# A change to a kernel

A Trainium2 kernel in Tile for eight cores. Each change is traced through the code before it is run; then its result is given, and at the end why.

## The inputs

From the reference program:

~~~python
D_MODEL = 1024
BATCH = 1
SEQ = 512
DEPTH = 1
CHUNK = 64
N_MIXERS = 2
N_GDN_LAYERS = (DEPTH + N_MIXERS - 1) // N_MIXERS
N_SB_LAYERS = DEPTH // N_MIXERS
GDN_HEAD_DIM = 128
GDN_QK_HEADS = D_MODEL // GDN_HEAD_DIM
GDN_V_HEADS = 2 * GDN_QK_HEADS
GDN_KEY_DIM = GDN_QK_HEADS * GDN_HEAD_DIM
GDN_VAL_DIM = GDN_V_HEADS * GDN_HEAD_DIM
GDN_CONV_DIM = 2 * GDN_KEY_DIM + GDN_VAL_DIM
GDN_IN_DIM = GDN_CONV_DIM + GDN_VAL_DIM + 2 * GDN_V_HEADS
CONV_WIDTH = 4
SB_HEAD_DIM = 64
SB_HEADS = D_MODEL // SB_HEAD_DIM
Q_BLOCK = 128
FFN_HIDDEN = -(-(8 * D_MODEL) // (3 * 256)) * 256
EPS = 1e-6
kernel_name = "hybrid_gdn_stickbreaking_trunk"
_drawn_inputs = setup_float32
def setup_float32(seed: int = 0) -> dict:
    key = jax.random.key(0)
    ks = jax.random.split(key, 20)
    nrm = jax.random.normal
    f32 = jnp.float32
    x = nrm(ks[0], (BATCH, SEQ, D_MODEL), f32)
    gdn_w_in = nrm(ks[1], (N_GDN_LAYERS, D_MODEL, GDN_IN_DIM), f32) * D_MODEL ** -0.5
    gdn_conv_w = nrm(ks[2], (N_GDN_LAYERS, GDN_CONV_DIM, CONV_WIDTH), f32) * CONV_WIDTH ** -0.5
    gdn_a_log = jnp.log(jax.random.uniform(ks[3], (N_GDN_LAYERS, GDN_V_HEADS), f32, 1.0, 16.0))
    dt = jnp.exp(jax.random.uniform(ks[4], (N_GDN_LAYERS, GDN_V_HEADS), f32,
                                    math.log(1e-3), math.log(1e-1)))
    gdn_dt_bias = dt + jnp.log(-jnp.expm1(-dt))
    gdn_norm_w = 1.0 + 0.02 * nrm(ks[5], (N_GDN_LAYERS, GDN_HEAD_DIM), f32)
    gdn_w_out = nrm(ks[6], (N_GDN_LAYERS, GDN_VAL_DIM, D_MODEL), f32) * GDN_VAL_DIM ** -0.5
    sb_w_qkv = nrm(ks[7], (N_SB_LAYERS, D_MODEL, 3 * D_MODEL), f32) * D_MODEL ** -0.5
    sb_w_o = nrm(ks[8], (N_SB_LAYERS, D_MODEL, D_MODEL), f32) * D_MODEL ** -0.5
    mix_norm_w = 1.0 + 0.02 * nrm(ks[9], (DEPTH, D_MODEL), f32)
    ffn_norm_w = 1.0 + 0.02 * nrm(ks[10], (DEPTH, D_MODEL), f32)
    ffn_w_gate = nrm(ks[11], (DEPTH, D_MODEL, FFN_HIDDEN), f32) * D_MODEL ** -0.5
    ffn_w_up = nrm(ks[12], (DEPTH, D_MODEL, FFN_HIDDEN), f32) * D_MODEL ** -0.5
    ffn_w_down = nrm(ks[13], (DEPTH, FFN_HIDDEN, D_MODEL), f32) * FFN_HIDDEN ** -0.5
    final_norm_w = 1.0 + 0.02 * nrm(ks[14], (D_MODEL,), f32)
    return {"x": x, "gdn_w_in": gdn_w_in, "gdn_conv_w": gdn_conv_w, "gdn_a_log": gdn_a_log,
            "gdn_dt_bias": gdn_dt_bias, "gdn_norm_w": gdn_norm_w, "gdn_w_out": gdn_w_out,
            "sb_w_qkv": sb_w_qkv, "sb_w_o": sb_w_o, "mix_norm_w": mix_norm_w,
            "ffn_norm_w": ffn_norm_w, "ffn_w_gate": ffn_w_gate, "ffn_w_up": ffn_w_up,
            "ffn_w_down": ffn_w_down, "final_norm_w": final_norm_w}
def setup_float32(seed=0):
    import zlib
    import numpy as np
    out = dict(_drawn_inputs(seed))
    spreads = {}
    factors = {'gdn_norm_w': 4.45, 'mix_norm_w': 2.993, 'ffn_norm_w': 4.415, 'final_norm_w': 2.871}
    for name, (base, spread) in spreads.items():
        noise = np.random.default_rng([zlib.crc32(name.encode()), seed]).standard_normal(out[name].shape)
        drawn = base * np.exp(spread * noise) if base else spread * noise
        out[name] = __import__('jax').numpy.asarray(drawn.astype(out[name].dtype))
    for name, factor in factors.items():
        out[name] = (out[name] * factor).astype(out[name].dtype)
    return out
def setup_inputs():
    return {k: jnp.asarray(v).astype(jnp.bfloat16) for k, v in setup_float32(0).items()}
~~~

## The kernel

This version passes the check below.

~~~python
from concourse import mybir, masks
import concourse.bass as bass
from concourse.kernels.custom_comms import mesh
AF = mybir.ActivationFunctionType
ALU = mybir.AluOpType
BF = mybir.dt.bfloat16
F32 = mybir.dt.float32
G8 = [list(range(8))]
EPS = 1e-6
def input_shard_spec():
    return {
        "ffn_w_gate": (None, None, "hbm"),
        "ffn_w_up": (None, None, "hbm"),
        "ffn_w_down": (None, "hbm", None),
    }
def bc(ap, axis, n):
    a = ap.unsqueeze(axis)
    shp = list(a.shape)
    shp[axis] = n
    return a.broadcast_to(shp)
def kernel(tc, ins, outs):
    nc = tc.nc
    V, S, P, T = nc.vector, nc.scalar, nc.gpsimd, nc.tensor
    x = ins["x"][0]
    w_in = ins["gdn_w_in"][0].rearrange("(k p) n -> p k n", p=128)
    with tc.sbuf_pool(name="sb", bufs=1) as sb, tc.psum_pool(name="ps", bufs=8) as pp:
        def tl(shape, dt, name, tag=None):
            if tag:
                return sb.tile(shape, dt, name=name, tag=tag)
            return sb.tile(shape, dt, name=name)
        def bank(name, dt=F32, shape=None, tag="t"):
            return pp.tile(shape or [128, 512], dt, name=name, tag=tag, bufs={"t": 4, "f": 3, "s": 1}[tag])
        xt = [tl([128, 1024], BF, f"xt{n}", f"xt{n}") for n in range(4)]
        nrm = tl([17, 128], BF, "nrm")
        mxn = tl([8, 128], BF, "mxn")
        for n in range(4):
            nc.sync.dma_start(xt[n][:], x[n * 128 : (n + 1) * 128, :])
        nc.scalar.dma_start(mxn[:], ins["mix_norm_w"][0].rearrange("(k p) -> k p", p=128))
        pid = nc.sync.partition_id()
        wk = tl([128, 8, 128], BF, "wk", "wk")
        wq = tl([128, 8, 128], BF, "wq", "wq")
        wv = tl([128, 8, 256], BF, "wv", "wv")
        wz = tl([128, 8, 256], BF, "wz", "wz")
        wba = tl([128, 8, 4], BF, "wba")
        cw = tl([128, 4, 4], BF, "cw")
        dt_b = tl([128, 2], BF, "dt_b")
        al_b = tl([128, 2], BF, "al_b")
        cv = ins["gdn_conv_w"][0]
        nc.sync.dma_start(wk[:], w_in[:, :, bass.ds(pid * 128 + 1024, 128)])
        nc.sync.dma_start(cw[:, 1, :], cv[bass.ds(pid * 128 + 1024, 128), :])
        nc.sync.dma_start(wba[:, :, 0:2], w_in[:, :, bass.ds(pid * 2 + 6144, 2)])
        nc.sync.dma_start(wba[:, :, 2:4], w_in[:, :, bass.ds(pid * 2 + 6160, 2)])
        nc.sync.dma_start(dt_b[:], ins["gdn_dt_bias"][0:1, bass.ds(pid * 2, 2)].partition_broadcast(128))
        nc.sync.dma_start(al_b[:], ins["gdn_a_log"][0:1, bass.ds(pid * 2, 2)].partition_broadcast(128))
        nc.sync.dma_start(cw[:, 2:4, :], cv[bass.ds(pid * 256 + 2048, 256), :].rearrange("(v p) j -> p v j", p=128))
        nc.sync.dma_start(cw[:, 0, :], cv[bass.ds(pid * 128, 128), :])
        nc.sync.dma_start(wv[:], w_in[:, :, bass.ds(pid * 256 + 2048, 256)])
        nc.sync.dma_start(wq[:], w_in[:, :, bass.ds(pid * 128, 128)])
        nc.sync.dma_start(wz[:], w_in[:, :, bass.ds(pid * 256 + 4096, 256)])
        nc.sync.dma_start(nrm[0:8, :], ins["ffn_norm_w"][0].rearrange("(k p) -> k p", p=128))
        nc.sync.dma_start(nrm[8:16, :], ins["final_norm_w"].rearrange("(k p) -> k p", p=128))
        nc.sync.dma_start(nrm[16:17, :], ins["gdn_norm_w"][0:1, :])
        xo = tl([64, 1024], BF, "xo")
        nc.sync.dma_start(xo[:], x[bass.ds(pid * 64, 64), :])
        wo = tl([128, 16, 1024], BF, "wo")
        for i in range(4):
            nc.sync.dma_start(wo[:, 4 * i : 4 * i + 4, :], ins["gdn_w_out"][0, 512 * i : 512 * i + 512, :].rearrange("(k p) n -> p k n", p=128))
        wgr = ins["ffn_w_gate"][0].rearrange("(k p) n -> p k n", p=128)
        wur = ins["ffn_w_up"][0].rearrange("(k p) n -> p k n", p=128)
        wdr = ins["ffn_w_down"][0].rearrange("(i p) n -> p i n", p=128)
        G = [(0, 4), (4, 8), (8, 11)]
        wg = [tl([128, 8, 128 * (b - a)], BF, f"wg{i}") for i, (a, b) in enumerate(G)]
        wu = [tl([128, 8, 128 * (b - a)], BF, f"wu{i}") for i, (a, b) in enumerate(G)]
        wd = {}
        for i, (a, b) in enumerate(G):
            nc.sync.dma_start(wg[i][:], wgr[:, :, 128 * a : 128 * b])
            nc.sync.dma_start(wu[i][:], wur[:, :, 128 * a : 128 * b])
        def loadd(i, n, tag):
            t = tl([128, n, 1024], BF, f"wd{i}", tag)
            for j in range(n):
                wd[i + j] = t[:, j]
            nc.sync.dma_start(t[:], wdr[:, i : i + n, :])
        HS = [slice(0, 64), slice(64, 128)]
        E = mybir.EngineType
        v42 = lambda t: t.rearrange("p (n h) -> p n h", h=2)
        idb = tl([128, 128], BF, "idb")
        mhalf = tl([128, 8], F32, "mhalf")
        Ub = tl([128, 128], BF, "Ub")
        BDb = tl([128, 128], BF, "BDb")
        Lb = tl([128, 128], BF, "Lb")
        halfb = tl([128, 2, 128], BF, "halfb")
        mi = tl([128, 64], BF, "mi")
        ms = tl([128, 64], BF, "ms")
        U64 = tl([128, 64], BF, "U64")
        L64 = tl([128, 64], BF, "L64")
        ones = tl([128, 128], BF, "ones")
        warm = tl([128, 512], BF, "warm")
        nw = tl([128, 28], F32, "nw")
        hT = tl([128, 8, 512], BF, "hT", "big0")
        ssx = tl([128, 4], F32, "ssx")
        rx = tl([128, 4], F32, "rx")
        dg = tl([128, 4, 4, 128], BF, "dg", "dg")
        pj = tl([128, 4, 515], BF, "pj", "pj")
        rb = tl([128, 512], F32, "rb", "rb")
        psm = bank("psm", tag="s")
        pba = psm[:, 0:16].rearrange("p (n c) -> p n c", c=4)
        pst = psm[:, 32:64]
        def mkdg(eng, g):
            eng.tensor_tensor(dg[:, g], bc(idb[:], 1, 4), bc(cw[:, g, :], 2, 128), ALU.mult)
        def proj(gi, w, tag="f"):
            p = bank("pproj", tag=tag)
            for k in range(8):
                T.matmul(p[:], w[:, k, :], hT[:, k, :], start=(k == 0), stop=(k == 7))
            V.tensor_tensor(pj[:, gi, 3:515], p[:], rb[:], ALU.mult)
        def dummy(n):
            for _ in range(n):
                T.matmul(pwarm[:], warm[:, 0:128], warm[:], start=True, stop=True)
        b16 = tl([128, 128], BF, "b16")
        b32 = tl([128, 128], BF, "b32")
        def blockdiag(b, n):
            nb_ = 128 // n
            P.memset(b[:], 1.0)
            v = b[:].rearrange("p (a f) -> p a f", f=n)
            P.affine_select(out=v, in_=v, compare_op=ALU.is_ge, fill=0.0, base=0, pattern=[[-n, nb_], [0, n]], channel_multiplier=1)
            P.affine_select(out=v, in_=v, compare_op=ALU.is_ge, fill=0.0, base=n - 1, pattern=[[n, nb_], [0, n]], channel_multiplier=-1)
        with tc.manual_schedule(engines={E.PE, E.Activation, E.DVE, E.Pool}):
            S.preload_act_table_set("natural_log_exp_and_others")
            tpair = T.partition_id() // 2
            rxh = tl([128, 4], BF, "rxh")
            rxl = tl([128, 4], BF, "rxl")
            pwarm = bank("pwarm", tag="f")
            V.memset(warm[:], 0.0)
            V.memset(pj[:, :, 0:3], 0.0)
            vpair = V.partition_id() // 2
            spair = S.partition_id() // 2
            masks.make_identity(nc, idb[:])
            P.memset(mhalf[:], -0.5)
            P.memset(Ub[:], 1.0)
            P.affine_select(out=Ub[:], in_=Ub[:], compare_op=ALU.is_ge, fill=0.0, base=0, pattern=[[1, 128]], channel_multiplier=-1)
            P.memset(Ub[0:64, 64:128], 0.0)
            P.memset(BDb[:], 0.0)
            P.memset(BDb[0:64, 0:64], 1.0)
            P.memset(BDb[64:128, 64:128], 1.0)
            P.memset(ones[:], 1.0)
            dummy(5)
            pnw = bank("pnw", BF, [128, 28], "f")
            pt = {}
            for hf in range(2):
                for kk in range(2):
                    pt[hf, kk] = bank(f"pt{hf}{kk}", BF, [128, 4, 256])
            def xtr(n):
                for k in range(8):
                    T.transpose(pt[n // 2, k // 4][:, k % 4, (n % 2) * 128 : (n % 2) * 128 + 128], xt[n][:, k * 128 : (k + 1) * 128], idb[:])
            def xsq(n):
                junk = sb.tile([128, 1024], BF, name="junk", bufs=1)
                S.activation(junk[:], xt[n][:], AF.Square, scale=1.0 / 32, accum_out=ssx[:, n : n + 1])
            def xr(a, b):
                P.tensor_scalar(ssx[:, a:b], ssx[:, a:b], EPS, None, ALU.add)
                P.tensor_tensor(rx[:, a:b], ssx[:, a:b], mhalf[:, a:b], ALU.pow)
            def xev(eng, hf, k):
                cs = slice(hf * 256, hf * 256 + 256)
                src = pt[hf, k // 4][:, k % 4, :]
                if eng is S:
                    S.activation(hT[:, k, cs], src, AF.Copy, scale=nw[:, 20 + k : 21 + k])
                else:
                    V.tensor_scalar(hT[:, k, cs], src, nw[:, 20 + k : 21 + k], None, ALU.mult)
            xtr(0)
            T.transpose(pnw[:, 20:28], mxn[:], idb[0:8, 0:8])
            junk0 = tl([128, 1024], BF, "junk0", "QT")
            V.scalar_tensor_tensor(junk0[:], xt[0][:], 1.0 / 1024, xt[0][:], ALU.mult, ALU.mult, accum_out=ssx[:, 0:1])
            V.tensor_copy(nw[:, 20:28], pnw[:, 20:28])
            xtr(1)
            P.tensor_tensor(Lb[:], BDb[:], Ub[:], ALU.subtract)
            P.memset(mi[:], 0.0)
            P.memset(ms[:], 0.0)
            for hs in HS:
                P.affine_select(out=ms[hs], in_=ms[hs], compare_op=ALU.is_gt, fill=-30000.0, base=0, pattern=[[-1, 64]], channel_multiplier=1)
            for k in range(8):
                xev(V, 0, k)
            xsq(1)
            xtr(2)
            xtr(3)
            xsq(2)
            for hs in HS:
                P.affine_select(out=mi[hs], in_=mi[hs], compare_op=ALU.is_ge, fill=-30000.0, base=0, pattern=[[1, 64]], channel_multiplier=-1)
            blockdiag(b16, 16)
            blockdiag(b32, 32)
            xr(0, 3)
            for k in range(4):
                xev(V, 1, k)
            xsq(3)
            xr(3, 4)
            for hs in HS:
                P.tensor_copy(L64[hs], Lb[hs, hs])
            for k in range(4, 8):
                xev(S, 1, k)
            V.tensor_copy(rxh[:], rx[:])
            V.tensor_tensor(rxl[:], rx[:], rxh[:], ALU.subtract)
            mkdg(V, 1)
            for hs in HS:
                P.tensor_copy(U64[hs], Ub[hs, hs])
            P.memset(halfb[:], 0.0)
            P.memset(halfb[0:64, 0, :], 1.0)
            P.memset(halfb[64:128, 1, :], 1.0)
            dummy(3)
            pk_ = bank("pprojk", tag="f")
            prb = bank("prb", tag="f")
            def kproj(hf, ks):
                cs = slice(hf * 256, hf * 256 + 256)
                for k in ks:
                    T.matmul(pk_[:, cs], wk[:, k, :], hT[:, k, cs], start=(k == 0), stop=(k == 7))
            def baproj(hf):
                for n in (2 * hf, 2 * hf + 1):
                    for k in range(8):
                        T.matmul(pba[:, n, :], hT[:, k, n * 128 : (n + 1) * 128], wba[:, k, :], start=(k == 0), stop=(k == 7))
            def rbmm(ns):
                for n in ns:
                    T.matmul(prb[:, n * 128 : (n + 1) * 128], rxh[:, n : n + 1].broadcast_to([128, 128]), idb[:], start=True, stop=False)
                    T.matmul(prb[:, n * 128 : (n + 1) * 128], rxl[:, n : n + 1].broadcast_to([128, 128]), idb[:], start=False, stop=True)
            kproj(0, range(8))
            baproj(0)
            kproj(1, range(4))
            rbmm((0, 1, 2, 3))
            kproj(1, range(4, 8))
            baproj(1)
            pEs = bank("pEs", F32, [128, 8, 64])
            pEi = bank("pEi", F32, [128, 8, 64])
            T.matmul(pEs[:], idb[:], bc(ms[:], 1, 8), start=True, stop=False)
            T.matmul(pEi[:], idb[:], bc(mi[:], 1, 8), start=True, stop=False)
            u = tl([128, 2, 4, 2], F32, "u")
            V.tensor_tensor(u[:, 0], pba[:, :, 2:4], bc(rx[:], 2, 2), ALU.mult)
            V.scalar_tensor_tensor(u[:, 1], pba[:, :, 0:2], -1.0, bc(rx[:], 2, 2), ALU.mult, ALU.mult)
            V.tensor_tensor(u[:, 0], u[:, 0], bc(dt_b[:], 1, 4), ALU.add)
            uf = u[:].rearrange("p a n h -> p (a n h)")
            ua = tl([128, 16], F32, "ua")
            V.scalar_tensor_tensor(ua[:], uf, -1.0, uf, ALU.mult, ALU.max)
            for hf in range(2):
                cs = slice(hf * 256, hf * 256 + 256)
                S.activation(rb[:, cs], prb[:, cs], AF.Copy)
                V.tensor_tensor(pj[:, 1, 3 + hf * 256 : 259 + hf * 256], pk_[:, cs], rb[:, cs], ALU.mult)
            eA = tl([128, 2], F32, "eA")
            S.activation(eA[:], al_b[:], AF.Exp)
            S.activation(ua[:], ua[:], AF.Exp, scale=-1.0)
            S.activation(ua[:], ua[:], AF.Ln, bias=1.0)
            S.preload_act_table_set("exp_and_others")
            sp = tl([128, 16], F32, "sp")
            V.scalar_tensor_tensor(sp[:], uf, 0.0, ua[:], ALU.max, ALU.add)
            g = tl([128, 8], F32, "g")
            gb = tl([128, 8], BF, "gb")
            gl = tl([128, 8], BF, "gl")
            lb = tl([128, 2, 8], BF, "lb")
            V.scalar_tensor_tensor(v42(gb[:]), v42(sp[:, 0:8]), -1.0, bc(eA[:], 1, 4), ALU.mult, ALU.mult)
            gL = tl([128, 8, 64], BF, "gL", "BT")
            gU = tl([128, 8, 64], BF, "gU", "W2")
            st = tl([128, 7, 8], F32, "st")
            V.tensor_scalar(st[:, 5], sp[:, 8:16], -1.0, None, ALU.mult)
            V.tensor_scalar(lb[:, 0], sp[:, 8:16], -1.0, None, ALU.mult)
            V.tensor_tensor(lb[:, 1], st[:, 5], lb[:, 0], ALU.subtract)
            V.tensor_tensor(gL[:], bc(L64[:], 1, 8), bc(gb[:], 2, 64), ALU.mult)
            P.tensor_tensor(gU[:], bc(U64[:], 1, 8), bc(gb[:], 2, 64), ALU.mult)
            V.scalar_tensor_tensor(v42(g[:]), v42(sp[:, 0:8]), -1.0, bc(eA[:], 1, 4), ALU.mult, ALU.mult)
            V.tensor_tensor(gl[:], g[:], gb[:], ALU.subtract)
            mkdg(P, 2)
            mkdg(P, 3)
            id64 = tl([128, 64], BF, "id64")
            m16 = tl([128, 64], BF, "m16")
            m32 = tl([128, 64], BF, "m32")
            m64 = tl([128, 64], BF, "m64")
            mplus = tl([128, 4], F32, "mplus")
            P.memset(mplus[:], 0.5)
            for hs in HS:
                P.tensor_copy(m16[hs], b16[hs, hs])
                P.tensor_copy(id64[hs], idb[hs, hs])
                P.tensor_tensor(m32[hs], b32[hs, hs], b16[hs, hs], ALU.subtract)
                P.tensor_tensor(m64[hs], ones[hs, hs], b32[hs, hs], ALU.subtract)
            mkdg(P, 0)
            pck = bank("pck")
            kth = tl([128, 512], F32, "kth", "W1")
            kT = tl([128, 512], BF, "kT", "kT")
            sqk = tl([128, 512], BF, "sqk")
            c0, c1 = slice(0, 256), slice(256, 512)
            bv = [bank("pv0"), None]
            def vproj(h, ks):
                for k in ks:
                    T.matmul(bv[h][:], wv[:, k, 128 * h : 128 * h + 128], hT[:, k, :], start=(k == 0), stop=(k == 7))
            for hf in range(2):
                cs = slice(hf * 256, hf * 256 + 256)
                for j in range(4):
                    T.matmul(pck[:, cs], dg[:, 1, j, :], pj[:, 1, hf * 256 + j : hf * 256 + j + 256], start=(j == 0), stop=(j == 3))
            for i in range(2):
                T.matmul(pEs[:], idb[:], bc(lb[:, i], 2, 64), start=False, stop=False)
            vproj(0, range(0, 2))
            T.matmul(pEs[:], Ub[:], gL[:], start=False, stop=True)
            vproj(0, range(2, 5))
            for i, lh in enumerate((Ub[:], BDb[:], halfb[:, 0, :], halfb[:, 1, :])):
                T.matmul(pst[:, 8 * i : 8 * i + 8], lh, gb[:], start=True, stop=False)
                T.matmul(pst[:, 8 * i : 8 * i + 8], lh, gl[:], start=False, stop=True)
            T.matmul(pEi[:], Lb[:], gU[:], start=False, stop=True)
            vproj(0, range(5, 8))
            ex = tl([128, 7, 8], F32, "ex")
            Es = tl([128, 8, 64], BF, "Es", "Es")
            pKK = bank("pKK", F32, [128, 4, 64], "f")
            psk = psm[:, 96:100]
            rk2 = tl([128, 4], F32, "rk2")
            rk = tl([128, 4], F32, "rk")
            Ns = [tl([128, 4, 64], BF, f"N{i}") for i in range(2)]
            S.activation(kth[:, c0], pck[:, c0], AF.Tanh, scale=0.5)
            S.activation(kth[:, c1], pck[:, c1], AF.Tanh, scale=0.5)
            S.activation(Es[:], pEs[:], AF.Exp)
            V.scalar_tensor_tensor(kT[:, c0], kth[:, c0], 1.0, pck[:, c0], ALU.add, ALU.mult)
            V.scalar_tensor_tensor(kT[:, c1], kth[:, c1], 1.0, pck[:, c1], ALU.add, ALU.mult)
            V.tensor_tensor(sqk[:, c0], kT[:, c0], kT[:, c0], ALU.mult)
            V.tensor_copy(st[:, 0:4, :].rearrange("p a b -> p (a b)"), pst[:, 0:32])
            V.tensor_tensor(st[:, 6], st[:, 0], st[:, 5], ALU.add)
            V.tensor_tensor(st[:, 4], st[:, 1], st[:, 0], ALU.subtract)
            S.activation(sqk[:, c1], kT[:, c1], AF.Square)
            for n in range(4):
                for c in range(2):
                    ks = kT[:, n * 128 + c * 64 : n * 128 + c * 64 + 64]
                    T.matmul(pKK[HS[c], n, :], ks, ks, start=True, stop=True)
            for n in range(4):
                T.matmul(psk[:, n : n + 1], sqk[:, n * 128 : (n + 1) * 128], ones[:, 0:1], start=True, stop=True)
            pkr = bank("pkr", BF, [128, 4, 128])
            for n in range(4):
                T.transpose(pkr[:, n, :], kT[:, n * 128 : (n + 1) * 128], idb[:])
            bv[1] = bank("pv1", tag="f")
            vproj(1, range(0, 5))
            Esv = Es[:].rearrange("p (n h) j -> p n h j", h=2)
            V.tensor_scalar(rk2[:], psk[:], -1.0, -4 * EPS, ALU.mult, ALU.add)
            V.reciprocal(rk2[:], rk2[:])
            def mkN(i):
                for n in (2 * i, 2 * i + 1):
                    V.scalar_tensor_tensor(Ns[i][:, 2 * (n % 2) : 2 * (n % 2) + 2, :], bc(pKK[:, n, :], 1, 2), rk2[:, n : n + 1], Esv[:, n], ALU.mult, ALU.mult)
            mkN(0)
            mkN(1)
            V.tensor_tensor(pj[:, 2, 3:515], bv[0][:], rb[:], ALU.mult)
            Ei = tl([128, 4, 2, 64], BF, "Ei")
            kr = tl([128, 4, 128], BF, "kr")
            exb = tl([128, 7, 8], BF, "exb")
            nbg = tl([128, 8], BF, "nbg")
            S.activation(kr[:], pkr[:], AF.Copy)
            S.activation(Ei[:].rearrange("p n h j -> p (n h) j"), pEi[:], AF.Exp)
            S.activation(ex[:].rearrange("p a b -> p (a b)"), st[:].rearrange("p a b -> p (a b)"), AF.Exp)
            S.preload_act_table_set("silu_and_others")
            V.tensor_copy(exb[:].rearrange("p a b -> p (a b)"), ex[:].rearrange("p a b -> p (a b)"))
            V.tensor_tensor(v42(nbg[:]), v42(ex[:, 6]), bc(rk2[:], 2, 2), ALU.mult)
            P.tensor_scalar(rk[:], rk2[:], -1.0, None, ALU.mult)
            P.tensor_tensor(rk[:], rk[:], mplus[:], ALU.pow)
            kbn = tl([128, 8, 128], BF, "kbn", "kbn")
            P.tensor_tensor(kbn[:].rearrange("p (n h) d -> p n h d", h=2), bc(kr[:], 2, 2), bc(v42(nbg[:]), 3, 128), ALU.mult)
            dE = tl([128, 8, 64], BF, "dE")
            P.tensor_tensor(dE[:], bc(id64[:], 1, 8), bc(exb[:, 0], 2, 64), ALU.mult)
            def mm(out, lhsT, rhs, start=True, stop=True):
                for m in range(4):
                    for c in range(2):
                        T.matmul(out[HS[c], m, :], lhsT[HS[c], m, :], rhs[HS[c], m, :], start=start, stop=(start or m == 3))
            def pb(name, dt=F32):
                return bank(name, dt, [128, 4, 64])
            D = [dict(N=Ns[i]) for i in range(2)]
            kd = tl([128, 8, 128], BF, "kd", "kd")
            def tstep(name, f, eng, add=None):
                def run():
                    ps_ = []
                    for i in range(2):
                        p = pb("p" + name)
                        f(p, D[i])
                        ps_.append(p)
                    for i in range(2):
                        t = tl([128, 4, 64], BF, f"{name}_{i}")
                        if add == "I":
                            V.tensor_tensor(t[:], ps_[i][:], bc(id64[:], 1, 4), ALU.add)
                        elif add:
                            V.tensor_tensor(t[:], ps_[i][:], D[i][add][:], ALU.add)
                        elif eng[i] == "S":
                            S.activation(t[:], ps_[i][:], AF.Copy)
                        else:
                            V.tensor_copy(t[:], ps_[i][:])
                        D[i][name] = t
                return run
            def first():
                ps_ = []
                for i in range(2):
                    d = D[i]
                    pNT = pb("pNT", BF)
                    ps_.append(pNT)
                    for m in range(4):
                        for c in range(2):
                            T.transpose(pNT[HS[c], m, :], Ns[i][HS[c], m, :], idb[HS[c], HS[c]])
                    for nm in ("N16", "T1", "N16T", "NT", "B32T", "B64T"):
                        d[nm] = tl([128, 4, 64], BF, f"{nm}_{i}")
                    V.tensor_tensor(d["N16"][:], Ns[i][:], bc(m16[:], 1, 4), ALU.mult)
                    V.tensor_tensor(d["N16T"][:], pNT[:], bc(m16[:], 1, 4), ALU.mult)
                for i in range(2):
                    S.activation(D[i]["NT"][:], ps_[i][:], AF.Copy)
                for i in range(2):
                    d = D[i]
                    V.tensor_tensor(d["T1"][:], d["N16"][:], bc(id64[:], 1, 4), ALU.add)
                for i in range(2):
                    P.tensor_tensor(D[i]["B32T"][:], D[i]["NT"][:], bc(m32[:], 1, 4), ALU.mult)
            def pool3():
                for i in range(2):
                    P.tensor_tensor(D[i]["B64T"][:], D[i]["NT"][:], bc(m64[:], 1, 4), ALU.mult)
            def e_q():
                V.tensor_tensor(pj[:, 0, 3:515], bq[0][:], rb[:], ALU.mult)
            bq = []
            def u_q(ks):
                def f():
                    if not bq:
                        bq.append(bank("pq", tag="f"))
                    for k in ks:
                        T.matmul(bq[0][:], wq[:, k, :], hT[:, k, :], start=(k == 0), stop=(k == 7))
                return f
            def e_kd(m):
                S.activation(kd[:, m, :], kr[:, m // 2, :], AF.Copy, scale=ex[:, 4, m : m + 1])
            W1 = tl([128, 8, 128], BF, "W1", "W1")
            W2 = tl([128, 8, 64], BF, "W2", "W2")
            GT = tl([128, 8, 128], BF, "GT", "GT")
            BT = tl([128, 8, 64], BF, "BT", "BT")
            def mmw(p, lhsT, rhs, i, start=True):
                for m in range(4):
                    for c in range(2):
                        T.matmul(p[HS[c], m, :], lhsT[HS[c], m, :], rhs[HS[c], 4 * i + m, :], start=start, stop=(start or m == 3))
            def w1(i):
                p = bank("pW1", F32, [128, 4, 128])
                mmw(p, D[i]["T5"], kd, i)
                S.activation(W1[:, 4 * i : 4 * i + 2, :], p[:, 0:2], AF.Copy)
                V.tensor_copy(W1[:, 4 * i + 2 : 4 * i + 4, :], p[:, 2:4])
            def w2(i):
                p = pb("pW2")
                mmw(p, D[i]["T5"], ATf, i)
                S.activation(W2[:, 4 * i : 4 * i + 4, :], p[:], AF.Copy)
            def gt(i):
                p = bank("pGT", F32, [128, 4, 128])
                T.matmul(p[:], idb[:], W1[:, 4 * i : 4 * i + 4, :], start=True, stop=False)
                mmw(p, D[i]["X2"], W1, i, start=False)
                S.activation(GT[:, 4 * i : 4 * i + 2, :], p[:, 0:2], AF.Copy)
                V.tensor_copy(GT[:, 4 * i + 2 : 4 * i + 4, :], p[:, 2:4])
            def bt(i):
                p = pb("pBT")
                mmw(p, D[i]["X2"], W2, i)
                V.tensor_tensor(BT[:, 4 * i : 4 * i + 4, :], p[:], W2[:, 4 * i : 4 * i + 4, :], ALU.add)
            crit = [
                first,
                tstep("P2", lambda p, d: mm(p, d["N16T"], d["N16"]), "VS"),
                tstep("P2T", lambda p, d: mm(p, d["N16"], d["N16T"]), "SV"),
                tstep("P4", lambda p, d: mm(p, d["P2T"], d["P2"]), "VS"),
                tstep("P4T", lambda p, d: mm(p, d["P2"], d["P2T"]), "SV"),
                tstep("T2", lambda p, d: mm(p, d["P2T"], d["T1"]), "V", "T1"),
                tstep("P8T", lambda p, d: mm(p, d["P4"], d["P4T"]), "V", "I"),
                tstep("T3", lambda p, d: mm(p, d["P4T"], d["T2"]), "V", "T2"),
                tstep("T4", lambda p, d: mm(p, d["P8T"], d["T3"]), "VS"),
                tstep("T4T", lambda p, d: mm(p, d["T3"], d["P8T"]), "SV"),
                tstep("X", lambda p, d: mm(p, d["B32T"], d["T4"]), "VS"),
                tstep("T5", lambda p, d: mm(p, d["T4T"], d["X"]), "V", "T4"),
                tstep("X2", lambda p, d: mm(p, d["B64T"], d["T5"]), "VS"),
            ]
            qT = tl([128, 512], BF, "qT", "qT")
            qr = tl([128, 4, 128], BF, "qr")
            AT = tl([128, 4, 2, 64], BF, "AT")
            ATf = AT[:].rearrange("p n h j -> p (n h) j")
            sqq = tl([128, 512], BF, "sqq")
            s2 = tl([128, 4], F32, "s2")
            sq = tl([128, 4], F32, "sq")
            vsc = tl([128, 8], BF, "vsc")
            vh = tl([128, 4, 2, 128], BF, "vh", "vh")
            vb = tl([128, 8, 128], BF, "vb", "vb")
            sz = tl([128, 4, 256], BF, "sz", "sz")
            B = {}
            def u_qconv():
                B["pcq"] = p = bank("pcq", tag="f")
                for j in range(4):
                    T.matmul(p[:], dg[:, 0, j, :], pj[:, 0, j : j + 512], start=(j == 0), stop=(j == 3))
            def e_qconv():
                S.activation(qT[:], B["pcq"][:], AF.Silu)
                P.tensor_tensor(sqq[:], qT[:], qT[:], ALU.mult)
            def u_qk():
                B["pQK"] = p = bank("pQK", F32, [128, 4, 64], "f")
                for n in range(4):
                    for c in range(2):
                        cs = slice(n * 128 + c * 64, n * 128 + c * 64 + 64)
                        T.matmul(p[HS[c], n, :], kT[:, cs], qT[:, cs], start=True, stop=True)
                B["pqr"] = p = bank("pqr", BF, [128, 4, 128], "f")
                for n in range(4):
                    T.transpose(p[:, n, :], qT[:, n * 128 : (n + 1) * 128], idb[:])
            qk_s = tl([128, 4, 64], BF, "qk_s")
            def e_qk():
                S.activation(qk_s[:], B["pQK"][:], AF.Copy)
                S.activation(qr[:], B["pqr"][:], AF.Copy)
                V.tensor_tensor(AT[:], bc(qk_s[:], 2, 2), Ei[:], ALU.mult)
            def u_psq():
                for n in range(4):
                    T.matmul(psm[:, 128 + n : 129 + n], sqq[:, n * 128 : (n + 1) * 128], ones[:, 0:1], start=True, stop=True)
            def e_psq():
                V.tensor_scalar(s2[:], psm[:, 128:132], EPS, 16384.0, ALU.add, ALU.mult)
                V.reciprocal(s2[:], s2[:])
                V.tensor_scalar(sq[:], s2[:], 128.0, None, ALU.mult)
                P.tensor_tensor(sq[:], sq[:], mplus[:], ALU.pow)
            def e_v1():
                V.tensor_tensor(pj[:, 3, 3:515], bv[1][:], rb[:], ALU.mult)
            def u_v1(ks):
                def f():
                    if bv[1] is None:
                        bv[1] = bank("pv1", tag="f")
                    vproj(1, ks)
                return f
            def u_vconv(half):
                def f():
                    B["pvc", half] = p = bank("pvc", F32, [128, 2, 2, 128], "f")
                    for h in range(2):
                        for n2 in range(2):
                            n = half * 2 + n2
                            for j in range(4):
                                T.matmul(p[:, n2, h, :], pj[:, 2 + h, n * 128 + j : n * 128 + j + 128], dg[:, 2 + h, j, :], start=(j == 0), stop=(j == 3))
                return f
            def e_vconv(half):
                if half == 0:
                    V.tensor_tensor(v42(vsc[:]), v42(ex[:, 5]), bc(rk[:], 2, 2), ALU.mult)
                S.activation(vh[:, half * 2 : half * 2 + 2], B["pvc", half][:], AF.Silu)
                ms_ = slice(4 * half, 4 * half + 4)
                P.tensor_tensor(vb[:, ms_], vh[:, half * 2 : half * 2 + 2].rearrange("p n h d -> p (n h) d"), bc(vsc[:, ms_], 2, 128), ALU.mult)
            def u_z(n, part):
                def f():
                    if part == 0:
                        B["pz", n] = bank("pz", F32, [128, 256], "f")
                    for k in range(4 * part, 4 * part + 4):
                        T.matmul(B["pz", n][:], hT[:, k, n * 128 : (n + 1) * 128], wz[:, k, :], start=(k == 0), stop=(k == 7))
                return f
            def e_z(n):
                e_za(n)
                e_zb(n)
            def e_za(n):
                S.activation(sz[:, n, :], B["pz", n][:], AF.Silu, scale=rx[:, n : n + 1])
            def e_zb(n):
                P.tensor_tensor(sz[:, n, :], sz[:, n, :], sq[:, n : n + 1].broadcast_to([128, 256]), ALU.mult)
            nop = lambda: None
            def u_nw():
                pnw = B["pnw"] = bank("pnw2", BF, [128, 28], "f")
                T.transpose(pnw[:, 0:17], nrm[:], idb[0:17, 0:17])
            def seq(*fs):
                def f():
                    for g_ in fs:
                        g_()
                return f
            kds = lambda *ms_: (lambda: [e_kd(m) for m in ms_])
            fill = [
                (u_v1(range(5, 8)), nop),
                (u_q(range(0, 3)), e_v1),
                (u_q(range(3, 6)), pool3),
                (u_q(range(6, 8)), nop),
                (u_vconv(0), seq(e_q, kds(0, 1))),
                (nop, lambda: e_vconv(0)),
                (u_vconv(1), kds(2, 3)),
                (nop, lambda: e_vconv(1)),
                (u_qconv, seq(e_qconv, kds(4, 5))),
                (nop, nop),
                (u_qk, seq(e_qk, kds(6, 7))),
                (u_z(0, 0), nop),
                (u_z(0, 1), nop),
            ]
            pend = nop
            for c_, (uu, ee) in zip(crit, fill):
                c_()
                pend()
                uu()
                pend = ee
            pend()
            for i in range(4):
                loadd(i, 1, f"xt{i}")
            for i, tg_ in enumerate(("wv", "dg", "pj")):
                loadd(4 + 2 * i, 2, tg_)
            loadd(10, 1, "wk")
            QT = tl([128, 2, 8, 64], BF, "QT", "QT")
            MT = tl([128, 2, 8, 128], BF, "MT", "MT")
            def op_M(i, c, eng):
                p = bank("pMT", F32, [128, 4, 128])
                for m in range(4):
                    T.matmul(p[:, m, :], kbn[HS[c], 4 * i + m, :], GT[HS[c], 4 * i + m, :], start=True, stop=True)
                o_ = MT[:, c, 4 * i : 4 * i + 4, :]
                if eng is V:
                    V.tensor_copy(o_, p[:])
                else:
                    S.activation(o_, p[:], AF.Copy)
            def op_Q(i, c):
                p = bank("pQT", F32, [128, 4, 64], "f")
                for m in range(4):
                    mm_ = 4 * i + m
                    T.matmul(p[:, m, :], qr[HS[c], mm_ // 2, :], dE[HS[c], mm_, :], start=True, stop=False)
                    T.matmul(p[:, m, :], kbn[HS[c], mm_, :], BT[HS[c], mm_, :], start=False, stop=True)
                S.activation(QT[:, c, 4 * i : 4 * i + 4, :], p[:], AF.Copy)
            Ss = [None, None]
            hist = []
            og = tl([128, 8, 128], BF, "og", "og")
            oT = tl([128, 2, 512], BF, "oT")
            oss = tl([128, 8], F32, "oss")
            orr = tl([128, 8], F32, "orr")
            GV = {}
            def op_GV(ch):
                if ch > 6:
                    return
                n, c = ch // 2, ch % 2
                GV[ch] = p = bank("pGV", F32, [128, 2, 128])
                for h in range(2):
                    T.matmul(p[:, h, :], GT[HS[c], 2 * n + h, :], vb[HS[c], 2 * n + h, :], start=(h == 0), stop=(ch == 0 and h == 1))
            def chain(ch):
                n, c = ch // 2, ch % 2
                hist.append(list(Ss))
                if ch == 7:
                    return
                p = GV[ch]
                if ch > 0:
                    for h in range(2):
                        T.matmul(p[:, h, :], MT[:, c, 2 * n + h, :], Ss[h][:], start=False, stop=(h == 1))
                for h in range(2):
                    m = 2 * n + h
                    Sn = sb.tile([128, 128], BF, name=f"S{h}_{ch}")
                    if ch > 0:
                        V.scalar_tensor_tensor(Sn[:], Ss[h][:], ex[:, 2 + c, m : m + 1], p[:, h, :], ALU.mult, ALU.add)
                    else:
                        V.tensor_copy(Sn[:], p[:, h, :])
                    Ss[h] = Sn
                if ch >= 1:
                    op_GV(ch + 2)
            def outmm(n):
                B["po", n] = po = bank("po", F32, [128, 2, 128], "f" if n < 1 else "t")
                for h in range(2):
                    for c in range(2):
                        T.matmul(po[HS[c], h, :], BT[HS[c], 2 * n + h, :], vb[HS[c], 2 * n + h, :], start=(h == 0), stop=(n == 0 and c == 0 and h == 1))
                for c in range(2):
                    if n == 0 and c == 0:
                        continue
                    for h in range(2):
                        T.matmul(po[HS[c], h, :], QT[:, c, 2 * n + h, :], hist[2 * n + c][h][:], start=False, stop=(h == 1))
            def outa(n):
                po = B["po", n]
                for h in range(2):
                    m = 2 * n + h
                    jk = sb.tile([128, 128], BF, name="jk", bufs=2)
                    S.activation(jk[:], po[:, h, :], AF.Square, accum_out=oss[:, m : m + 1])
                ms2 = slice(2 * n, 2 * n + 2)
                V.tensor_scalar(orr[:, ms2], oss[:, ms2], s2[:, n : n + 1], EPS, ALU.mult, ALU.add)
                P.tensor_tensor(orr[:, ms2], orr[:, ms2], mhalf[:, 0:2], ALU.pow)
            def outb(n):
                po = B["po", n]
                for h in range(2):
                    m = 2 * n + h
                    V.scalar_tensor_tensor(og[:, m, :], po[:, h, :], orr[:, m : m + 1], sz[:, n, h * 128 : h * 128 + 128], ALU.mult, ALU.mult)
            def outc(n):
                p = bank("poT", BF, [128, 2, 128])
                for h in range(2):
                    T.transpose(p[:, h, :], og[:, 2 * n + h, :], idb[:])
                S.activation(oT[:, :, n * 128 : (n + 1) * 128], p[:], AF.Copy, scale=nw[:, 16:17])
            z = lambda n, part: u_z(n, part)()
            def dummy2(n):
                for _ in range(n):
                    T.matmul(B["pw2"][:], warm[:, 0:128], warm[:], start=True, stop=True)
            w1(0)
            w1(1)
            w2(0)
            e_za(0)
            w2(1)
            z(1, 0)
            gt(0)
            u_psq()
            z(1, 1)
            bt(0)
            op_GV(0)
            op_GV(1)
            op_M(0, 1, V)
            chain(0)
            op_M(0, 0, S)
            gt(1)
            e_psq()
            e_zb(0)
            z(2, 0)
            op_GV(2)
            e_za(1)
            e_zb(1)
            chain(1)
            u_nw()
            V.tensor_copy(nw[:, 0:17], B["pnw"][:, 0:17])
            op_M(1, 0, S)
            z(2, 1)
            chain(2)
            e_z(2)
            bt(1)
            op_Q(0, 1)
            op_M(1, 1, S)
            z(3, 0)
            chain(3)
            op_Q(0, 0)
            z(3, 1)
            chain(4)
            e_z(3)
            outmm(0)
            outa(0)
            op_Q(1, 0)
            chain(5)
            outmm(1)
            op_Q(1, 1)
            chain(6)
            outa(1)
            outmm(2)
            outb(0)
            chain(7)
            outmm(3)
            B["pw2"] = bank("pwarm2", tag="f")
            dummy2(2)
            outa(2)
            outb(1)
            outa(3)
            outc(0)
            outc(1)
            outb(2)
            dummy2(1)
            outc(2)
            outb(3)
            outc(3)
            dummy2(7)
            yb = [tl([128, 2, 512], BF, f"yb_{j}", ("kd", "kbn", "QT", "GT")[j]) for j in range(4)]
            for j in range(4):
                P.memset(yb[j][:], 0.0)
            S.preload_act_table_set("sqrt_and_others")
        oA = tl([128, 8, 2, 64], BF, "oA")
        mesh.tile_mesh_alltoall_device(tc, oA[:], oT[:], "R p h (S t) -> S p R h t", replica_groups=G8)
        epsb = tl([128, 1], F32, "epsb")
        P.memset(epsb[:], EPS)
        with tc.manual_schedule(engines={E.PE, E.Activation, E.DVE}):
            pxo = bank("pxo", BF, [128, 8, 64], "f")
            for k in range(8):
                T.transpose(pxo[:, k, :], xo[:, k * 128 : (k + 1) * 128], idb[0:64, 0:64])
            xoT = tl([128, 8, 64], BF, "xoT")
            S.activation(xoT[:], pxo[:], AF.Copy)
            x1 = tl([128, 8, 64], F32, "x1")
            x2 = tl([128, 8, 64], F32, "x2")
            sqx = tl([128, 8, 64], BF, "sqx")
            sqy = tl([128, 8, 64], BF, "sqy")
            rr = tl([128, 64], F32, "rr")
            rA = tl([128, 8, 64], F32, "rA", "wq")
            h2 = [tl([128, 2, 64], BF, f"h2_{j}") for j in range(4)]
            h2A = [tl([128, 8, 2, 64], BF, f"h2A_{j}", ("og", "W1", None, None)[j]) for j in range(4)]
            pn = bank("pn", F32, [128, 64], "s")
            def normmm(j):
                for c in (2 * j, 2 * j + 1):
                    T.matmul(pn[:], ones[:], sqx[:, c, :], start=(c == 0), stop=(c == 7))
            for j in range(4):
                js = slice(2 * j, 2 * j + 2)
                px1 = bank("px1", F32, [128, 2, 64])
                for c in range(2):
                    cc_ = 2 * j + c
                    for r in range(8):
                        for h in range(2):
                            T.matmul(px1[:, c, :], wo[:, 2 * r + h, cc_ * 128 : (cc_ + 1) * 128], oA[:, r, h, :], start=(r == 0 and h == 0), stop=(r == 7 and h == 1))
                if j:
                    normmm(j - 1)
                V.tensor_tensor(x1[:, js], px1[:], xoT[:, js], ALU.add)
                V.tensor_tensor(h2[j][:], x1[:, js], bc(nw[:, 2 * j : 2 * j + 2], 2, 64), ALU.mult)
                S.activation(sqx[:, js], x1[:, js], AF.Square)
            normmm(3)
            S.activation(rr[:], pn[:], AF.Sqrt, scale=1.0 / 1024, bias=epsb[:, 0:1])
            V.reciprocal(rr[:], rr[:])
            S.preload_act_table_set("silu_and_others")
        with tc.collective(replica_groups=G8, shared_outs=[t[:] for t in h2A] + [rA[:]], sems=5) as cc:
            incs = []
            for j in range(4):
                incs.append(cc.remote_dma_broadcast_einops(h2A[j][:], h2[j][:], remote_sem=cc.sems[j], repeat="R p c t -> S p R c t"))
            incs.append(cc.remote_dma_broadcast_einops(rA[:], rr[:], remote_sem=cc.sems[4], repeat="R p t -> S p R t"))
            for j in range(4):
                cc.wait_inc(cc.sems[j], incs[j], acquire=[h2A[j][:]])
            cc.wait_inc(cc.sems[4], incs[4], acquire=[rA[:]])
        act = [tl([128, b - a, 128], BF, f"act{i}", ("kT", "qT", "Es")[i]) for i, (a, b) in enumerate(G)]
        yA = [tl([128, 8, 2, 64], BF, f"yA_{j}", ("vh", "vb", "sz", "rb")[j]) for j in range(4)]
        rP = tl([128, 128], F32, "rP")
        rbf = tl([128, 128], BF, "rbf")
        with tc.manual_schedule(engines={E.PE, E.Activation, E.DVE}):
            pgu = {}
            for gi in range(3):
                for kind in "gu":
                    pgu[gi, kind] = bank("pgu", F32, [128, 4, 128], "t" if gi < 2 else "f")
            def gmm(gi, kind, ks):
                lo, hi = G[gi]
                w = (wg if kind == "g" else wu)[gi]
                for a in range(hi - lo):
                    for k in ks:
                        T.matmul(pgu[gi, kind][:, a, :].rearrange("p (r t) -> p r t", t=64), w[:, k, a * 128 : a * 128 + 128], h2A[k // 2][:, bass.ds(tpair * 2, 2), k % 2, :], start=(k == 0 and a == 0), stop=(k == 7 and a == hi - lo - 1))
            V.tensor_copy(rP[:].rearrange("p (r t) -> p r t", t=64), rA[:, bass.ds(vpair * 2, 2)])
            V.tensor_copy(rbf[:], rP[:])
            for gi in range(3):
                for kind in "gu":
                    gmm(gi, kind, (0, 1))
            srs = {}
            def gate(gi):
                n = G[gi][1] - G[gi][0]
                gmm(gi, "g", range(2, 8))
                tg = tl([128, 4, 128], F32, "tg", "MT")
                sg = sb.tile([128, 4, 128], BF, name="sg", bufs=1)
                srs[gi] = sb.tile([128, 4, 128], BF, name="sr", bufs=2)
                V.tensor_tensor(tg[:, 0:n], pgu[gi, "g"][:, 0:n], bc(rP[:], 1, n), ALU.mult)
                S.activation(sg[:, 0:n], tg[:, 0:n], AF.Silu)
                V.tensor_tensor(srs[gi][:, 0:n], sg[:, 0:n], bc(rbf[:], 1, n), ALU.mult)
            def up(gi):
                n = G[gi][1] - G[gi][0]
                gmm(gi, "u", range(2, 8))
                V.tensor_tensor(act[gi][:], pgu[gi, "u"][:, 0:n], srs[gi][:, 0:n], ALU.mult)
            gate(0)
            up(0)
            gate(1)
            gate(2)
            S.preload_act_table_set("sqrt_and_others")
            up(1)
            up(2)
            py = {}
            def down(j, gs):
                if j not in py:
                    py[j] = bank("py", F32, [128, 2, 128])
                for c in range(2):
                    cs = slice((2 * j + c) * 128, (2 * j + c) * 128 + 128)
                    for gi in gs:
                        for i in range(*G[gi]):
                            T.matmul(py[j][:, c, :], wd[i][:, cs], act[gi][:, i - G[gi][0], :], start=(i == 0 and c == 0), stop=(i == 10 and c == 1))
            def dev(j):
                if j % 2 == 0:
                    V.tensor_copy(yb[j][:, :, bass.ds(vpair * 128, 128)], py[j][:])
                else:
                    S.activation(yb[j][:, :, bass.ds(spair * 128, 128)], py[j][:], AF.Copy)
            down(0, (0, 1))
            down(0, (2,))
            dev(0)
            for j in range(1, 4):
                down(j, (0, 1, 2))
                dev(j)
        with tc.collective(replica_groups=G8, shared_outs=[t[:] for t in yA], sems=4) as cc:
            incs = []
            for j in range(4):
                incs.append(cc.remote_dma_broadcast_einops(yA[j][:], yb[j][:], remote_sem=cc.sems[j], rearrange="R p c (S t) -> S p R c t"))
            for j in range(4):
                cc.wait_inc(cc.sems[j], incs[j], acquire=[yA[j][:]])
        yo = [tl([128, 256], BF, f"yo_{j}") for j in range(2)]
        yO = [tl([128, 8, 256], BF, f"yO_{j}", ("wg0", "wz")[j]) for j in range(2)]
        y2 = tl([128, 8, 64], BF, "y2")
        rc = tl([128, 1], F32, "rc")
        with tc.manual_schedule(engines={E.PE, E.Activation, E.DVE}):
            pnc = bank("pnc", F32, [128, 1], "s")
            pf_ = [bank(f"pfin{f}", BF, [128, 2, 128], "t") for f in range(2)]
            def ysum(j):
                js = slice(2 * j, 2 * j + 2)
                V.tensor_tensor(x2[:, js], yA[j][:, bass.ds(vpair * 2, 1)].rearrange("p o c t -> p (o c) t"), x1[:, js], ALU.add)
                V.tensor_tensor(x2[:, js], yA[j][:, bass.ds(vpair * 2 + 1, 1)].rearrange("p o c t -> p (o c) t"), x2[:, js], ALU.add)
                S.activation(sqy[:, js], x2[:, js], AF.Square)
                V.tensor_tensor(y2[:, js], x2[:, js], bc(nw[:, 8 + 2 * j : 10 + 2 * j], 2, 64), ALU.mult)
            def yfin(j):
                for c in (2 * j, 2 * j + 1):
                    for a in range(2):
                        T.matmul(pnc[HS[a], :], sqy[:, c, :], ones[:, 0:1], start=(c == 0), stop=(c == 7))
                for c in (2 * j, 2 * j + 1):
                    T.transpose(pf_[(c % 4) // 2][HS[c // 4], c % 2, :], y2[:, c, :], idb[:])
            for j in range(4):
                ysum(j)
                yfin(j)
            S.activation(rc[:], pnc[:], AF.Sqrt, scale=1.0 / 1024, bias=epsb[:, 0:1])
            V.reciprocal(rc[:], rc[:])
            V.tensor_scalar(yo[0][:], pf_[0][:].rearrange("p a b -> p (a b)"), rc[:, 0:1], None, ALU.mult)
            S.activation(yo[1][:], pf_[1][:].rearrange("p a b -> p (a b)"), AF.Copy, scale=rc[:, 0:1])
        with tc.collective(replica_groups=G8, shared_outs=[t[:] for t in yO], sems=2) as cc:
            incs = []
            for j in range(2):
                incs.append(cc.remote_dma_broadcast_einops(yO[j][:], yo[j][:], remote_sem=cc.sems[j], repeat="R p f -> S p R f"))
            for j in range(2):
                cc.wait_inc(cc.sems[j], incs[j], acquire=[yO[j][:]])
        ov = outs[0][0].rearrange("(r t) (a f) -> a t r f", t=64, a=2)
        for j in range(2):
            fs = slice(256 * j, 256 * j + 256)
            nc.sync.dma_start(ov[0][:, :, fs], yO[j][0:64])
            nc.scalar.dma_start(ov[1][:, :, fs], yO[j][64:128])
~~~

## The check

Each version is built for the chip and then run in the instruction-level simulator with its race detector on. The run must end, and the outputs must be finite and agree with the reference within bounds. A version can fail by a data race, a semaphore race, a deadlock, NaN or inf, wrong values, a read of memory that it has not written, or a refusal by the build. The simulator fills memory that was never written with NaN and refuses most reads of bytes that still belong to an earlier tile. Tile gives a tile its slot at its first write; tiles of one tag take their slots in the order in which the code first writes them, while other ready work may be reordered; a deadlock over slots is found when the kernel is built.

## Change 1, to the kernel above

~~~diff
--- before.py
+++ after.py
@@ -1,6 +1,8 @@
 from concourse import mybir, masks
 import concourse.bass as bass
 from concourse.kernels.custom_comms import mesh
+from concourse.kernels.custom_comms.operand import DstId, remote_transfer
+from concourse.libnrt import PhysicalAddress, get_dma_mask_from_physical, logical_to_physical_core_id
 AF = mybir.ActivationFunctionType
 ALU = mybir.AluOpType
 BF = mybir.dt.bfloat16
@@ -18,6 +20,16 @@
     shp = list(a.shape)
     shp[axis] = n
     return a.broadcast_to(shp)
+def phys(arm, rank):
+    return logical_to_physical_core_id(arm.logical - arm.logical % 8 + rank, arm.node_id_4 & 1, trn_type="TRN2")
+def send(cc, arm, rank, pieces):
+    to = phys(arm, rank)
+    mask = get_dma_mask_from_physical(arm.pa.phys, to)
+    pa = PhysicalAddress.from_phys(to)
+    for src, dst, sem in pieces:
+        cc.remote_dma_fused([remote_transfer(dst_ids=[DstId(rid=pa.rid, pnc=pa.pnc)], dma_engine_mask=mask, remote_sem=sem.sem, src=src, dst=dst)])
+def incs_at(arm, rank, senders):
+    return sum(get_dma_mask_from_physical(phys(arm, r), phys(arm, rank)).bit_count() for r in senders)
 def kernel(tc, ins, outs):
     nc = tc.nc
     V, S, P, T = nc.vector, nc.scalar, nc.gpsimd, nc.tensor
@@ -142,7 +154,7 @@
             P.memset(BDb[0:64, 0:64], 1.0)
             P.memset(BDb[64:128, 64:128], 1.0)
             P.memset(ones[:], 1.0)
-            dummy(5)
+            dummy(3)
             pnw = bank("pnw", BF, [128, 28], "f")
             pt = {}
             for hf in range(2):
@@ -828,6 +840,9 @@
             for j in range(1, 4):
                 down(j, (0, 1, 2))
                 dev(j)
+        yO = [tl([128, 8, 256], BF, f"yO_{j}", ("wg0", "wz")[j]) for j in range(2)]
+        for t in yO:
+            nc.gpsimd.memset(t[:], 0.0)
         with tc.collective(replica_groups=G8, shared_outs=[t[:] for t in yA], sems=4) as cc:
             incs = []
             for j in range(4):
@@ -835,7 +850,6 @@
             for j in range(4):
                 cc.wait_inc(cc.sems[j], incs[j], acquire=[yA[j][:]])
         yo = [tl([128, 256], BF, f"yo_{j}") for j in range(2)]
-        yO = [tl([128, 8, 256], BF, f"yO_{j}", ("wg0", "wz")[j]) for j in range(2)]
         y2 = tl([128, 8, 64], BF, "y2")
         rc = tl([128, 1], F32, "rc")
         with tc.manual_schedule(engines={E.PE, E.Activation, E.DVE}):
@@ -861,11 +875,12 @@
             V.tensor_scalar(yo[0][:], pf_[0][:].rearrange("p a b -> p (a b)"), rc[:, 0:1], None, ALU.mult)
             S.activation(yo[1][:], pf_[1][:].rearrange("p a b -> p (a b)"), AF.Copy, scale=rc[:, 0:1])
         with tc.collective(replica_groups=G8, shared_outs=[t[:] for t in yO], sems=2) as cc:
-            incs = []
-            for j in range(2):
-                incs.append(cc.remote_dma_broadcast_einops(yO[j][:], yo[j][:], remote_sem=cc.sems[j], repeat="R p f -> S p R f"))
-            for j in range(2):
-                cc.wait_inc(cc.sems[j], incs[j], acquire=[yO[j][:]])
+            for arm in tc.SwitchCoreId([E.Pool], n=256):
+                me = arm.logical % 8
+                send(cc, arm, 0, [(yo[j][:], yO[j][:, me], cc.sems[j]) for j in range(2)])
+                if me == 0:
+                    for j in range(2):
+                        cc.wait_inc(cc.sems[j], incs_at(arm, 0, range(8)), acquire=[yO[j][:]])
         ov = outs[0][0].rearrange("(r t) (a f) -> a t r f", t=64, a=2)
         for j in range(2):
             fs = slice(256 * j, 256 * j + 256)
~~~

### Trace

1. The hunks, in order.
- Imports: `DstId`, `remote_transfer`, `PhysicalAddress` and two core-id helpers. No buffer.
- Helpers `phys`, `send`, `incs_at`: one remote DMA per piece, and a count of expected increments. They touch `cc.sems` and `yO`.
- `dummy(5)` becomes `dummy(3)`: PE matmuls into `pwarm`, tag "f".
- `yO` (tags "wg0" and "wz") moves above the `yA` collective and gains a Pool memset to 0.0.
- The old `yO` line is removed.
- The last collective: a broadcast to all cores plus waits on all cores becomes a send to rank 0 with a wait only where `me == 0`.

2. `dummy(3)`. Each call writes all of `pwarm[:]` from `warm`, with `start=True, stop=True`. `V.memset(warm[:], 0.0)` still precedes it. Does anything read `pwarm`, or rely on five writes? The later `dummy(3)` and `dummy2` also only write, and no line reads the bank. Every later PSUM tile opens with its own `start=True`. The number of first writes under tag "f" is unchanged. The Trainium skill's TensorE page ties busy time to the clock gate, which affects speed and not values. Closed.

3. Slots for the moved `yO`. `yO_0` is 8·256·2 = 4096 bytes per partition. Its tag "wg0" holds `wg[0]`, 8·512·2 = 8192 bytes. `yO_1` is 4096 bytes, and `wz` is 8·256·2 = 4096 bytes. Both fit, so there is no growth.
Can the first write now come too early? `wg[0]` is last read by `gate(0)` through `gmm(0, "g", range(2, 8))`, inside the manual block that ends before the memset. `wz` is last read by `z(3, 1)`. Both reads precede the memset in code, so Tile makes it wait for those releases.
Can the wait form a cycle? `gate(0)` needs `h2A` and `wg[0]`, neither of which depends on `yO` or on the `yA` collective. If Pool stands at the memset before the `yA` sends, it waits only for PE work that ends before `down`. Closed.

4. Is the memset legal? It is bf16 on Pool into SBUF over the whole tile, all 128 partitions. Pool is outside this manual schedule's set {PE, Activation, DVE}, and no PSUM is involved. Closed.

5. The send shapes. `yo[j][:]` is [128, 256], and `yO[j][:, me]` is [128, 256] with `me` from 0 to 7. For `me=0` the columns are elements 0 to 255, for `me=3` they are 768 to 1023, and for `me=7` they are 1792 to 2047, the end of the row. The eight destinations are disjoint and cover all of core 0's tile. The old form `R p f -> S p R f` placed sender R at index R too, so the layout on core 0 is unchanged.

6. Who writes `yo` before it is read? `yo[0]` comes from VectorE and `yo[1]` from ScalarE, both traced before the collective. The switch is a unit on Pool that reads both. Tile supplies the waits. Closed.

7. Core 0's memset against remote writes. Could a peer write land before core 0 zeroes the tile? The collective names `shared_outs=[t[:] for t in yO]`, and its ready signals are what peers wait for. The memset is an earlier access of the same tiles in trace order. Core 0 must also pass the `yA` collective, in which every peer takes part, before peers reach these sends. Whether `remote_dma_fused` itself waits for the ready signal is in code left out. The printed lines show no failure.

8. Semaphore counts. `send` uses mask(`arm.pa.phys` → core 0). `incs_at(arm, 0, range(8))` adds the bit counts of mask(`phys(arm, r)` → core 0) over r = 0 to 7. For each j there are eight senders and one DMA per sender, so each engine in the mask contributes its increments once. `sems[0]` and `sems[1]` are separate, so the two streams cannot satisfy each other's wait. The skill's DMA page warns against two in-flight DMAs sharing one semaphore where a partial count may be met. Here the wait is for the full total of all eight, so a shared semaphore leaves no partial pass. The sum depends on `arm.pa.phys` equalling `phys(arm, me)`, and both address the same core. That one mask bit stands for one increment is library behaviour not printed. No contradicting constant appears.

9. The removed waits. On cores 1 to 7 no `wait_inc` runs. Does a wait hang there, or does a stray increment arrive? Every `send` targets rank 0, so their two semaphores receive nothing and are not waited upon. No hang and no semaphore race follow. Their own sources `yo` are not rewritten afterwards.

10. What do the output DMAs then read? The code after the collective is unconditional:
`nc.sync.dma_start(ov[0][:, :, fs], yO[j][0:64])` and `nc.scalar.dma_start(ov[1][:, :, fs], yO[j][64:128])`.
On core 0, the read follows the waits in its arm, and `yO` holds all eight senders' rows, so the output is right.
On core 3, the writers of `yO_0` and `yO_1` under those names are the memset and nothing else. `send(cc, arm, 0, ...)` on core 3 writes core 0's memory, not its own. The bytes read are therefore 0.0 throughout, initialised and finite, with no remote writer to race. Core 3 writes zeros over all 512×1024 of its output. Cores 1, 2 and 4 to 7 do the same.

11. Does some later line repair those seven outputs? Nothing follows the four DMAs, and no output sharding is declared. `input_shard_spec` names only three weight inputs. The passing version gave every core the full result. The check asks that the outputs agree with the reference, and it does not say that only core 0's output is read. If each core's output is compared, seven are zero on every schedule. If only core 0's is compared, the values are right.

12. Weighing. Slots, counts, shapes and ordering on core 0 close, apart from library internals left out. The one certain effect is that cores 1 to 7 store zeros to `outs[0]`. Zeros are finite, so NaN and the unwritten-read refusal are avoided by `nc.gpsimd.memset(t[:], 0.0)`. Wrong values are the foremost forecast. A pass remains quite possible if only rank 0's output is examined, and the riskiest access would then be the remote write into core 0's `yO`, closed by `incs_at(arm, 0, range(8))`.

Verdict before the run: it gives wrong values (chance of passing: 46 in 100).

### Result

The version passed the check.

## Why change 1 passed

A near version read memory that it had not written, or went out of bounds:

~~~text
concourse.bass_interp.WorkerFailure: Worker process crashed during simulation: 3 (exit code 1), 4 (exit code 1), 6 (exit code 1), 8 (exit code 1)
Worker 3 raised RuntimeError: Attempt to read data for sbuf tensor yO_0_1843 (id: 215) accessed memory that's potentially conflicting with
- wg0_142 (line 42, id: 22)
(The other workers' errors are in this exception's `raised`, and on stderr.)
~~~

From that version to this one:

~~~diff
--- before.py
+++ after.py
@@ -841,4 +841,7 @@
                 down(j, (0, 1, 2))
                 dev(j)
+        yO = [tl([128, 8, 256], BF, f"yO_{j}", ("wg0", "wz")[j]) for j in range(2)]
+        for t in yO:
+            nc.gpsimd.memset(t[:], 0.0)
         with tc.collective(replica_groups=G8, shared_outs=[t[:] for t in yA], sems=4) as cc:
             incs = []
@@ -848,5 +851,4 @@
                 cc.wait_inc(cc.sems[j], incs[j], acquire=[yA[j][:]])
         yo = [tl([128, 256], BF, f"yo_{j}") for j in range(2)]
-        yO = [tl([128, 8, 256], BF, f"yO_{j}", ("wg0", "wz")[j]) for j in range(2)]
         y2 = tl([128, 8, 64], BF, "y2")
         rc = tl([128, 1], F32, "rc")
~~~

The change could most easily have broken on the cores that receive nothing. Every piece goes to rank 0 through `send(cc, arm, 0, ...)`, yet the output DMAs read `yO[j][0:64]` and `yO[j][64:128]` on every core. `nc.gpsimd.memset(t[:], 0.0)` keeps those reads legal: it is a local write of all of `yO_0` and `yO_1`, so each tile takes over its slot and holds zeros.

The near version lacked that memset. Its message says a read of `yO_0_1843` met bytes potentially conflicting with `wg0_142`, the earlier holder of the tag. Its diff holds only the memset and the earlier position of `yO`. The message fits the missing local write; no run separates the memset from the move.

On core 0 the sends fill `yO[j][:, me]`, eight disjoint 256-element slices of 2048, and the count over `range(8)` covers all senders. The settled join rule pads the other arms up to the largest total, so cores 1 to 7 do not hang. They store zeros and the run passed, so their outputs are likely not compared; the check's text does not say this.

On a chip. No chip run of this version is shown, and a pass in the simulator leaves that open.

The trace in hindsight. Step 12 went wrong. It ranked wrong values first because cores 1 to 7 store zeros, assuming those outputs are compared. Step 11 had left open which cores' outputs are compared. The printed code pointed the other way: `if me == 0` and `send(cc, arm, 0, ...)` make rank 0 the sole holder of the result, and the memset serves only legality on the others.

Step 9 said the semaphores on cores 1 to 7 "are not waited upon". By the settled rule a read after the join waits for the largest total, and the join pads those arms; that padding is why nothing hangs. Step 10 said that on core 0 the read follows the waits in its arm; `wait_inc` executes nothing there, and it is the output read after the join that waits for the count.

Step 7 leaned on passing the `yA` collective, although the `wait_inc` calls of that collective hold no engine here. A peer's `yo` comes from `x2`, whose reads of `yA` wait for all senders, core 0 included, and core 0's `yA` sends are written after its memset. That alone does not order the memset, since those sends read `yb` and not `yO`; the ready signals of the `yO` collective, which step 7 named, are the likelier link.

To carry over. When a broadcast becomes a send to one rank but every core still reads the destination, check that each non-receiving core writes that tile locally first, and settle whose output is compared before calling placeholder zeros a fault.
